# A change to a kernel

A Trainium2 kernel in raw Bass. Each change is traced through the code before it is run; then its result is given, and at the end why.

## The inputs

From the reference program:

~~~python
D_MODEL = 1024
BATCH = 1
SEQ = 256
DEPTH = 1
CHUNK = 64
RNN_WIDTH = 1024
RNN_BLOCKS = 16
RNN_BLOCK_DIM = RNN_WIDTH // RNN_BLOCKS
CONV_WIDTH = 4
LRU_C = 8.0
FOX_HEADS = 16
FOX_HEAD_DIM = 64
FOX_WIDTH = FOX_HEADS * FOX_HEAD_DIM
QUERY_BLOCK = 128
N_BRANCHES = 2
IN_COLS = 2 * RNN_WIDTH + 3 * FOX_WIDTH + FOX_HEADS + N_BRANCHES * D_MODEL
N_EXPERTS = 32
TOP_K = 4
D_FF = 1024
SWIGLU_LIMIT = 7.0
SWIGLU_ALPHA = 1.702
RMS_EPS = 1e-6
kernel_name = "hybrid_rglru_fox_moe_block"
_drawn_inputs = setup_inputs
def setup_inputs(seed: int = 0) -> dict:
    key = jax.random.key(seed)
    ks = jax.random.split(key, 24)
    f32 = jnp.float32
    nrm = lambda k, shape, scale: jax.random.normal(k, shape, f32) * scale
    u = jax.random.uniform(ks[9], (RNN_WIDTH,), f32, 0.9, 0.999)
    sig_l = u ** (1.0 / LRU_C)
    lru_lambda = jnp.log(sig_l) - jnp.log1p(-sig_l)
    return {
        "x": nrm(ks[0], (BATCH, SEQ, D_MODEL), 1.0),
        "g_mix": 1.0 + nrm(ks[1], (D_MODEL,), 0.02),
        "w_in": nrm(ks[2], (D_MODEL, IN_COLS), D_MODEL ** -0.5),
        "conv_w": nrm(ks[3], (CONV_WIDTH, RNN_WIDTH), CONV_WIDTH ** -0.5),
        "conv_b": nrm(ks[4], (RNN_WIDTH,), 0.01),
        "w_rg": nrm(ks[5], (RNN_BLOCKS, RNN_BLOCK_DIM, RNN_BLOCK_DIM), RNN_BLOCK_DIM ** -0.5),
        "b_rg": nrm(ks[6], (RNN_WIDTH,), 0.01),
        "w_ig": nrm(ks[7], (RNN_BLOCKS, RNN_BLOCK_DIM, RNN_BLOCK_DIM), RNN_BLOCK_DIM ** -0.5),
        "b_ig": nrm(ks[8], (RNN_WIDTH,), 0.01),
        "lru_lambda": lru_lambda,
        "b_f": 2.0 + nrm(ks[10], (FOX_HEADS,), 0.1),
        "w_lru_out": nrm(ks[11], (RNN_WIDTH, D_MODEL), RNN_WIDTH ** -0.5),
        "w_fox_out": nrm(ks[12], (FOX_WIDTH, D_MODEL), FOX_WIDTH ** -0.5),
        "w_o": nrm(ks[13], (D_MODEL, D_MODEL), D_MODEL ** -0.5),
        "g_ffn": 1.0 + nrm(ks[14], (D_MODEL,), 0.02),
        "w_router": nrm(ks[15], (D_MODEL, N_EXPERTS), D_MODEL ** -0.5),
        "b_router": nrm(ks[16], (N_EXPERTS,), 0.01),
        "w_gate_up": nrm(ks[17], (N_EXPERTS, D_MODEL, 2 * D_FF), D_MODEL ** -0.5),
        "b_gate_up": nrm(ks[18], (N_EXPERTS, 2 * D_FF), 0.01),
        "w_down": nrm(ks[19], (N_EXPERTS, D_FF, D_MODEL), D_FF ** -0.5),
        "b_down": nrm(ks[20], (N_EXPERTS, D_MODEL), 0.01),
        "g_final": 1.0 + nrm(ks[21], (D_MODEL,), 0.02),
    }
def setup_inputs(seed=0):
    import zlib
    import numpy as np
    out = dict(_drawn_inputs(seed))
    spreads = {}
    factors = {'b_rg': 26.616, 'b_ig': 25.74, 'b_gate_up': 8.0, 'b_down': 8.0, 'g_final': 20.972}
    for name, (base, spread) in spreads.items():
        noise = np.random.default_rng([zlib.crc32(name.encode()), seed]).standard_normal(out[name].shape)
        drawn = base * np.exp(spread * noise) if base else spread * noise
        out[name] = __import__('jax').numpy.asarray(drawn.astype(out[name].dtype))
    for name, factor in factors.items():
        out[name] = (out[name] * factor).astype(out[name].dtype)
    return out
~~~

## The kernel

This version passes the check below. Parts that the changes do not touch are left out, as marked.

~~~python
import math
from contextlib import ExitStack
import numpy as np
import concourse.bass as bass
from concourse import mybir
F32 = mybir.dt.float32
F32R = mybir.dt.float32r
I32 = mybir.dt.int32
ALU = mybir.AluOpType
ACT = mybir.ActivationFunctionType
AX = mybir.AxisListType
P = 128
S, D = 256, 1024
TT = S // P
KT = D // P
HEADS, HD = 16, 64
F_REST, F_ROWS = 96, 112
N_EXP, TOP_K, FF = 32, 4, 1024
# ... lines 19 to 24 left out
CC = 256
CHUNK = 2048
MIX_RING = 8
SLOTS = 64
ROUNDS = S // SLOTS
PAIRS = N_EXP // 2
GU_CHUNKS, DN_CHUNKS = KT, KT // 2
EXP_CHUNKS = GU_CHUNKS + DN_CHUNKS
ALL_CHUNKS = N_EXP * EXP_CHUNKS
C_LRU, C_K, C_Q, C_V, C_LG, C_GL, C_GF, C_WL, C_WF, C_WO = (4 * i for i in range(10))
MIX_CHUNKS = 40
W_IN_COL = {C_LRU: 0, C_K: 3072, C_Q: 2048, C_V: 4096, C_LG: 1024, C_GL: 5136, C_GF: 6160}
F_COL = 5120
assert MIX_CHUNKS % MIX_RING == 0
# ... lines 39 to 52 stand in the diff
def hybrid_block(nc, x, g_mix, w_in, conv_w, conv_b, w_rg, b_rg, w_ig, b_ig, lru_lambda, b_f,
                 w_lru_out, w_fox_out, w_o, g_ffn, w_router, b_router, w_gate_up, b_gate_up,
                 w_down, b_down, g_final, out):
    ctx = ExitStack()
    with ctx:
# ... lines 58 to 60 left out
            return ctx.enter_context(nc.psum_tensor(name, [P, 512], F32))
        def sem(name):
            return ctx.enter_context(nc.semaphore(name))
        def alias(name, shape, dt, at):
# ... lines 65 to 71 stand in the diff
            at = where[0]
            where[0] += n
            return at
# ... lines 75 to 96 stand in the diff
        y_lo = alias("y_lo", [P, KT, S], F32R, i_at)
        LG = alias("LG", [P, KT, S], F32, lg_at)
        Q = alias("Q", [P, KT, S], F32, q_at)
        K = alias("K", [P, KT, S], F32, k_at)
        V = alias("V", [P, TT, D], F32, v_at)
# ... lines 102 to 114 stand in the diff
        same_half = sb("same_half", [P, P])
        rows = sb("rows", [NVEC, P])
        vec = sb("vec", [P, NVEC + KT])
        wr_at = room("wr_room", 4 * KT * N_EXP)
        wr = alias("wr", [P, KT, N_EXP], F32, wr_at)
        neg8 = sb("neg8", [F_ROWS, HEADS])
        neg8_r = sb("neg8_r", [F_ROWS, HEADS], F32R)
# ... lines 122 to 124 left out
        bf = sb("bf", [F_ROWS, 1])
# ... lines 126 to 133 left out
        wf = flat(V)[:, 0:KT * F_ROWS].rearrange("p (k n) -> p k n", k=KT)
        fz = flat(LG)[0:F_ROWS, 0:2048].rearrange("p (n s) -> p n s", n=8)
        cumf = fz[:, 7, :]
        cumf_part = alias("cumf_part", [F_ROWS, S], F32R, lg_at + 5 * 4 * S)
        hT32 = I
        mult = flat(lru_pad)[:, 0:2048].rearrange("p (j s) -> p j s", j=KT)
        xs = flat(K).rearrange("p (t d) -> p t d", t=TT)
        a_sq = flat(GL)[:, 0:2048].rearrange("p (j s) -> p j s", j=KT)
        mg = XC
        tmp = GL[:, 0:2, :]
# ... lines 144 to 156 stand in the diff
        bgu_raw, bdn_raw = raw[:, 0:1024], raw[:, 1024:1536]
        bgu = alias("bgu", [P, 1024], F32R, probs_at)
# ... lines 159 to 166 stand in the diff
        actT = gate.rearrange("p (j h s) -> p j h s", h=2, s=SLOTS)
        actT_late = alias("actT_late", [P, 512], F32, bias_at)[:, :].rearrange("p (j h s) -> p j h s", h=2, s=SLOTS)
        Y = flat(x_sb)[:, 1536:2048]
# ... lines 170 to 172 left out
        selW = alias("selW", [P, TT, 2, P], F32, bias_at)
        onehot = alias("onehot", [P, 2, P], F32R, wr_at)
        EW = N_EXP + TOP_K
        lg, rep, top8, msk, expw = (sb(n, [P, TT, w]) for n, w in (("lg", EW), ("rep", EW), ("top8", 8), ("msk", N_EXP), ("expw", N_EXP)))
        tri, ones = (alias(n, [P, P], F32, at)[:, :] for n, at in (("tri", bias_at), ("ones", bias_at + 4 * P)))
# ... lines 178 to 180 left out
        g4 = alias("g4", [4, 2 * P], F32, lg_at)
        gain = vec[:, V_GFFN:V_GFFN + KT].rearrange("p (i m) -> p m i", i=2)
        nothing = stat[:, 68:69]
        pj = [bank("pj0"), bank("pj1")]
        acc_pair = [ctx.enter_context(nc.psum_tensor(n, [P, 1024], F32)) for n in ("s", "pt")]
        ps, (pt, po) = ([both[:, 0:512], both[:, 512:1024]] for both in acc_pair)
        ga, gb = bank("ga"), bank("gb")
        ob = [po, ga]
# ... lines 189 to 195 stand in the diff
        ident_ready, pick_ready, causal_ready, neg8_ready, iota_ready, f_zeroed, tri_ready, ones_ready, gatew_zeroed = (
            sem(n) for n in ("ident_ready", "pick_ready", "causal_ready", "neg8_ready", "iota_ready", "f_zeroed", "tri_ready", "ones_ready",
                             "gatew_zeroed"))
        gp_step, act_step, dve_step = sem("gp_step"), sem("act_step"), sem("dve_step")
        chunk_done = sem("chunk_done")
        hi_ready, lo_front_ready, lo_back_ready = sem("hi_ready"), sem("lo_front_ready"), sem("lo_back_ready")
        act_evac, dve_evac = sem("act_evac"), sem("dve_evac")
        hT32_ready, hT_hi_ready, hT_lo_ready = sem("hT32_ready"), sem("hT_hi_ready"), sem("hT_lo_ready")
        y_hi_ready, y_lo_ready, o_hi_ready, o_lo_ready, m_hi_ready, m_lo_ready = (
            sem(n) for n in ("y_hi_ready", "y_lo_ready", "o_hi_ready", "o_lo_ready", "m_hi_ready", "m_lo_ready"))
        eps_ready, sumsq_ready, rms_ready, xs_ready, vec_psum, vec_ready, hT_psum, wr_ready = (
# ... lines 207 to 212 stand in the diff
        lam_abs, lam_exp, gelu_ready, gl_ready, gf_ready, ylru_ready, scans_done, merged_ready = (
            sem(n) for n in ("lam_abs", "lam_exp", "gelu_ready", "gl_ready", "gf_ready", "ylru_ready", "scans_done", "merged_ready"))
        f_psum, f_exp, cum_ready, s_psum, logits_ready, exp_ready, p_ready, pt_psum, pt_ready, o_psum, o_evac = (
            sem(n) for n in ("f_psum", "f_exp", "cum_ready", "s_psum", "logits_ready", "exp_ready", "p_ready", "pt_psum",
                             "pt_ready", "o_psum", "o_evac"))
        sumsq2, sumsq2_ready, rms2, rs2_ready, bgu_part_ready, bgu_split, rest_row_ready, h2T_psum, h2T_ready, router_psum, neg_top, exp_top, mask_ready, pos_psum = (
            sem(n) for n in ("sumsq2", "sumsq2_ready", "rms2", "rs2_ready", "bgu_part_ready", "bgu_split", "rest_row_ready", "h2T_psum", "h2T_ready", "router_psum", "neg_top",
                             "exp_top", "mask_ready", "pos_psum"))
        comb_ready, maxp_ready, maxT_psum, flag_ready = (
            sem(n) for n in ("comb_ready", "maxp_ready", "maxT_psum", "flag_ready"))
        sel_ready, selw_ready, onehot_ready, gathered, hga_ready, hgb_ready, gate_ready, up_ready, sig_ready, glu_ready, act_ready = (
            sem(n) for n in ("sel_ready", "selw_ready", "onehot_ready", "gathered", "hga_ready", "hgb_ready", "gate_ready",
                             "up_ready", "sig_ready", "glu_ready", "act_ready"))
        selw_transposed, selwt_ready, act_transposed, actT_ready, y_ready, scattered = (
            sem(n) for n in ("selw_transposed", "selwt_ready", "act_transposed", "actT_ready", "y_ready",
# ... lines 228 to 240 left out
        def _(sp):
            for t in range(TT):
                sp.dma_start(x_sb[:, t, :], x[0, t * P:(t + 1) * P, :]).then_inc(x_loaded[t], 16)
            def piece_src(e, m):
                if m < GU_CHUNKS // 2:
                    return w_gate_up[bass.ds(e, 1), 2 * m * P:2 * (m + 1) * P, :].rearrange("e (p i) n -> p (e i n)", i=2)
                j = m - GU_CHUNKS // 2
                return w_down[bass.ds(e, 1), 4 * j * P:4 * (j + 1) * P, :].rearrange("e (p i) n -> p (e i n)", i=4)
            def chunk_src(e, c):
                return piece_src(e, c // 2)[:, c % 2 * CHUNK:(c % 2 + 1) * CHUNK]
            def mix_split(c):
# ... lines 252 to 275 stand in the diff
                    for r0 in (0, F_REST):
                        sp.dma_start(wf[:, :, r0:r0 + HEADS], w_in[:, F_COL:F_COL + HEADS].rearrange("(k p) n -> p k n", p=P)).then_inc(small_loaded, 16)
                        sp.dma_start(bf[r0:r0 + HEADS, :], b_f.rearrange("(h a) -> h a", a=1)).then_inc(small_loaded, 16)
                    sp.dma_start(wr[:, :, :].rearrange("p (m i) n -> p m (i n)", i=2),
# ... lines 280 to 286 stand in the diff
                sp.dma_start(mix[c % MIX_RING].rearrange("p (k n) -> p k n", k=KT),
                             mixer_chunk_src(c)).then_inc(mix_loaded[c % MIX_RING], 16)
                if c == 7:
                    sp.wait_ge(gatew_zeroed, 1)
                    for w, bd in ((w_rg, wrg_bd), (w_ig, wig_bd)):
# ... lines 292 to 306 stand in the diff
            with sp.If(over > 0):
                sp.wait_ge(chunk_done, MIX_CHUNKS + ALL_CHUNKS)
                with sp.Fori(1, ROUNDS) as r:
# ... lines 310 to 316 stand in the diff
                    sp.wait_ge(final_ready, 2 * t + h + 1)
                    sp.dma_start(out[0, t * P:(t + 1) * P, h * 512:(h + 1) * 512],
                                 yo[:, t, h * 512:(h + 1) * 512]).then_inc(out_stored, 16)
            sp.wait_ge(out_stored, 16 * TT * 2)
        @block.gpsimd
        def _(g):
            steps = [0]
            def link(ins):
                steps[0] += 1
                ins.then_inc(gp_step, 1)
                g.wait_ge(gp_step, steps[0])
# ... lines 328 to 367 left out
        def _(act):
            steps = [0]
            def link(ins):
                steps[0] += 1
                ins.then_inc(act_step, 1)
                act.wait_ge(act_step, steps[0])
# ... lines 374 to 401 left out
            def after_chunk(c):
                if c + 2 < MIX_CHUNKS:
                    split(c + 2)
                if c < C_WL:
                    evac(c)
            def first_tap(c):
                act.wait_ge(pad_ready, 1)
                act.wait_ge(act_evac, c + 1)
                for j in (2 * c, 2 * c + 1):
                    act.activation(XC[:, j, :], lru_pad[:, j, 0:S], ACT.Identity, scale=vec[:, V_CONVW + j:V_CONVW + j + 1],
                                   bias=vec[:, V_CONVB + j:V_CONVB + j + 1]).then_inc(tap_ready, 1)
            split(0)
            act.wait_ge(vec_ready, 1)
            for b in range(4):
                act.wait_ge(hT_psum, b + 1)
                for j in (2 * b, 2 * b + 1):
                    ins = act.activation(hT_hi[:, j, :], xT_bank[b][:, j % 2 * S:(j % 2 + 1) * S], ACT.Identity,
                                         scale=vec[:, V_GMIX + j:V_GMIX + j + 1])
# ... lines 420 to 426 left out
            for j in range(KT):
                act.activation(hT32[:, j, :], xT_bank[j // 2][:, j % 2 * S:(j % 2 + 1) * S], ACT.Identity,
                               scale=vec[:, V_GMIX + j:V_GMIX + j + 1]).then_inc(hT32_ready, 1)
# ... lines 430 to 435 left out
            link(act.activation(fz[:, 0, :], ga[0:F_ROWS, 0:S], ACT.Identity, bias=bf[:, 0:1]))
            link(act.activation(fz[:, 1, :], fz[:, 0, :], ACT.Abs))
            act.activation(fz[:, 2, :], fz[:, 1, :], ACT.Exp, scale=-1.0).then_inc(f_exp, 1)
            act.wait_ge(lam_abs, 1)
            act.activation(lam[:, 1, :], lam[:, 0, :], ACT.Exp, scale=-1.0).then_inc(lam_exp, 1)
            for j in range(KT):
                after_chunk(C_K + j)
                act.wait_ge(gates_psum, j + 1)
                b = (ga, gb)[j % 2]
                act.activation(R[:, j, :], b[:, 0:S], ACT.Sigmoid, bias=vec[:, V_BRG + j:V_BRG + j + 1]).then_inc(ri_ready, 1)
# ... lines 446 to 457 stand in the diff
                        n = 2 * (s % 2) + q
                        act.activation(L[:, s % 2, lo:hi], L[:, s % 2, lo:hi], ACT.Exp, scale=1 / math.sqrt(HD),
                                       bias=stat[:, 8 + n:9 + n], accum_out=stat[:, 12 + n:13 + n]).then_inc(exp_ready, 1)
                if s % 2 == 0 and s >= 4:
# ... lines 462 to 468 stand in the diff
                    act.wait_ge(act_evac, C_LG + 4)
                    act.activation(LG[:, :, :], LG[:, :, :], ACT.Gelu_apprx_tanh).then_inc(gelu_ready, 1)
                if s == 10:
                    act.wait_ge(ylru_ready, 1)
                    act.wait_ge(scans_done, 1)
                    act.activation(y_hi[:, :, :], XC[:, :, :], ACT.Identity).then_inc(y_hi_ready, 1)
# ... lines 475 to 477 left out
                if s == 16:
                    act.wait_ge(act_evac, C_GF + 4)
                    act.activation(GF[:, :, :], GF[:, :, :], ACT.Sigmoid).then_inc(gf_ready, 1)
                    act.wait_ge(o_evac, 6)
                    act.activation(hT_hi[:, 0:6, :], Q[:, 0:6, :], ACT.Identity).then_inc(o_hi_ready, 1)
            act.wait_ge(o_psum, HEADS)
            act.activation(Q[:, KT - 1, :], ob[1][:, 0:S], ACT.Identity).then_inc(o_evac, 1)
            act.wait_ge(o_evac, KT)
            act.activation(hT_hi[:, 6:8, :], Q[:, 6:8, :], ACT.Identity).then_inc(o_hi_ready, 1)
# ... lines 487 to 498 stand in the diff
                    split(C_WO + c + 2)
                act.wait_ge(dve_evac, C_WO - C_WL + c + 1)
                for t in range(TT):
# ... lines 502 to 505 left out
                if c == 2:
                    act.wait_ge(late_loaded, 128)
                    act.wait_ge(rest_row_ready, 4)
                    act.activation(bgu_part[:, :], bgu_raw, ACT.Identity, scale=rest_row[:, 0:1]).then_inc(bgu_part_ready, 1)
                    act.activation(bdn_part[:, :], bdn_raw, ACT.Identity, scale=rest_row[:, 0:1]).then_inc(bgu_part_ready, 1)
# ... lines 511 to 525 left out
            def hg_copy(p):
                act.wait_ge(gathered, p * 2 + 1)
                for k in range(KT // 2):
                    ins = act.activation(hg[:, k, :, :], ga[:, k * P:(k + 1) * P].rearrange("p (i s) -> p i s", i=2), ACT.Identity,
                                         scale=gain[:, k // 2, k % 2:k % 2 + 1])
# ... lines 531 to 587 left out
        def _(dve):
            v = nc.vector
            steps = [0]
            def link(ins):
                steps[0] += 1
                ins.then_inc(dve_step, 1)
                dve.wait_ge(dve_step, steps[0])
# ... lines 595 to 612 left out
            def split_lower(c):
                dve.wait_ge(hi_ready, c + 1)
                src = mix[c % MIX_RING].rearrange("p (k n) -> p k n", k=KT)
                for half, ready in ((slice(0, KT // 2), lo_front_ready), (slice(KT // 2, KT), lo_back_ready)):
                    v.tensor_tensor(w_lo[c % 2][:, half, :], src[:, half, :], w_hi[c % 2][:, half, :].bitcast(F32),
                                    ALU.subtract).then_inc(ready, 1)
# ... lines 619 to 682 left out
            v.tensor_tensor(wr_rows, wr_rows, gain.unsqueeze(3).broadcast_to([P, KT // 2, 2, N_EXP]), ALU.mult).then_inc(wr_ready, 1)
            split_lower(10)
            half_log1p_end(fz[:, 3, :], fz[:, 4, :], fz[:, 5, :])
            split_lower(11)
            link(v.tensor_scalar(fz[:, 3, :], fz[:, 0, :], 0.0, None, ALU.min))
            link(v.scalar_tensor_tensor(fz[:, 4, :], fz[:, 5, :], -2.0, fz[:, 3, :], ALU.mult, ALU.add))
            link(v.memset(fz[:, 6, :], 1.0))
            link(v.tensor_tensor_scan(cumf, fz[:, 6, :], fz[:, 4, :], 0.0, ALU.mult, ALU.add))
# ... lines 691 to 697 stand in the diff
            decay(6)
            split_lower(13)
            decay(7)
            dve.wait_ge(cum_ready, 1)
            def merge_lru(c):
                dve.wait_ge(gl_ready, 1)
                dve.wait_ge(chunk_done, C_WL + c + 1)
                v.tensor_tensor(mg[:, 2 * c:2 * c + 2, :], pj[c % 2][:, :].rearrange("p (a s) -> p a s", a=2),
                                GL[:, 2 * c:2 * c + 2, :], ALU.mult).then_inc(dve_evac, 1)
            for s in range(HEADS + 2):
# ... lines 708 to 719 left out
                if s < HEADS:
# ... lines 721 to 723 left out
                    link(v.tensor_tensor(L[:, s % 2, :], ps[s % 2][:, 0:3 * P], causal[:, :], ALU.add))
                    n = 2 * (s % 2)
                    link(v.reduce_max(stat[:, 24:25], L[:, s % 2, 0:P], AX.X))
                    link(v.reduce_max(stat[:, 25:26], L[:, s % 2, P:3 * P], AX.X))
                    v.tensor_scalar(stat[:, 8 + n:10 + n], stat[:, 24:26], -1.0 / math.sqrt(HD), None,
                                    ALU.mult).then_inc(logits_ready, 1)
# ... lines 730 to 752 stand in the diff
                    dve.wait_ge(gelu_ready, 1)
                    v.tensor_tensor(XC[:, :, :], XC[:, :, :], LG[:, :, :], ALU.mult).then_inc(ylru_ready, 1)
                if s == 11:
                    dve.wait_ge(ylru_ready, 1)
                    dve.wait_ge(y_hi_ready, 1)
                    v.tensor_tensor(y_lo[:, :, :], XC[:, :, :], y_hi[:, :, :].bitcast(F32), ALU.subtract).then_inc(y_lo_ready, 1)
# ... lines 759 to 761 left out
            split_lower(31)
            merge_lru(1)
            dve.wait_ge(o_hi_ready, 2)
            v.tensor_tensor(hT_lo[:, 6:8, :], Q[:, 6:8, :], hT_hi[:, 6:8, :].bitcast(F32), ALU.subtract).then_inc(o_lo_ready, 1)
# ... lines 766 to 772 stand in the diff
                                GF[:, 2 * c:2 * c + 2, :], ALU.mult).then_inc(dve_evac, 1)
# ... lines 774 to 784 stand in the diff
                if C_WO + c + 2 < MIX_CHUNKS:
                    split_lower(C_WO + c + 2)
                dve.wait_ge(chunk_done, C_WO + c + 1)
                v.tensor_tensor(as_read(x2[:, :, c * CC:(c + 1) * CC]), x_sb[:, :, c * CC:(c + 1) * CC].rearrange("q t (n i) -> q t n i", i=2),
                                pj[c % 2][:, :].rearrange("q (t n i) -> q t n i", t=TT, i=2), ALU.add).then_inc(dve_evac, 1)
# ... lines 790 to 792 left out
            v.tensor_reduce(stat[:, 20:22], stat[:, 48:56].rearrange("p (t c) -> p t c", t=TT), AX.X, ALU.add).then_inc(sumsq2_ready, 1)
# ... lines 794 to 926 left out
        def _(pe):
            mm = nc.tensor.matmul
# ... lines 929 to 935 left out
            for j in range(KT):
                for t in range(TT):
                    if j == 0:
                        pe.wait_ge(xs_ready, t + 1)
                    c0 = S * (j % 2) + t * P
                    last = nc.tensor.transpose((ps[0], ps[1], pt, po)[j // 2][:, c0:c0 + P], xs[:, t, j * P:(j + 1) * P], ident[:, :])
                if j % 2:
                    last.then_inc(hT_psum, 1)
            def free_pj(c):
                if c - 2 >= C_WL:
                    pe.wait_ge(dve_evac, c - 1 - C_WL)
                elif c >= 2:
                    pe.wait_ge(act_evac, c - 1)
            def chunk(c):
                g = c // 4 * 4
                b = c % 2
                a_hi, a_lo = (y_hi, y_lo) if g in (C_WL, C_WO) else (hT_hi, hT_lo)
                pe.wait_ge(hi_ready, c + 1)
                pe.wait_ge(lo_front_ready, c + 1)
                free_pj(c)
                for a in range(2):
# ... lines 957 to 972 stand in the diff
                for n, (w, x_) in enumerate(((w_hi, hT_hi), (w_lo, hT_hi), (w_hi, hT_lo))):
                    for a in range(2):
                        for k in range(KT):
# ... lines 976 to 983 left out
                            last = mm((pj[0], gb)[a][:, 0:S], w[0][:, k, a * P:(a + 1) * P], x_[:, k, :],
                                      start=(n == 0 and k == 0), stop=(n == 2 and k == KT - 1))
                last.then_inc(chunk_done, 1)
# ... lines 987 to 992 left out
            for k in range(KT):
                last = mm(ga[0:F_ROWS, 0:S], wf[:, k, :], hT32[:, k, :], start=(k == 0), stop=(k == KT - 1))
            last.then_inc(f_psum, 1)
            for j in range(KT):
# ... lines 997 to 1004 left out
                b = (ga, gb)[j % 2]
                mm(b[:, 0:S], wrg_bd[:, j, :], XC[:, j, :], start=True, stop=True)
                mm(b[:, S:2 * S], wig_bd[:, j, :], XC[:, j, :], start=True, stop=True).then_inc(gates_psum, 1)
            for s in range(HEADS + 2):
                if s < HEADS and s % 2 == 0:
                    if s == 0:
                        pe.wait_ge(cum_ready, 1)
                    if s % 4 == 0:
                        pe.wait_ge(act_evac, C_Q + s // 4 + 1)
# ... lines 1014 to 1027 stand in the diff
                    pe.wait_ge(y_hi_ready, 1)
                    pe.wait_ge(y_lo_ready, 1)
                chunk(C_V + s)
                if 1 <= s <= HEADS:
# ... lines 1032 to 1034 left out
                    for b in range(3):
                        last = nc.tensor.transpose(pt[:, b * P:(b + 1) * P], L[:, (s - 1) % 2, b * P:(b + 1) * P], ident[:, :])
                    last.then_inc(pt_psum, 1)
                if s >= 3 and s % 2:
# ... lines 1039 to 1046 left out
                    for q, t, start in ((0, 0, True), (1, 0, True), (1, 1, False)):
                        for i in range(2):
                            last = mm(ob[j % 2][HD * i:HD * (i + 1), q * P:(q + 1) * P],
# ... lines 1050 to 1116 left out
            def gate_up(i, chunk_at, pair=None):
                for b in range(2):
                    mm(pj[b][:, :], onehot[:, i, :], bgu[:, b * 512:(b + 1) * 512], start=True, stop=False)
                for c in range(GU_CHUNKS):
# ... lines 1121 to 1123 left out
                    for q in range(4):
                        h = SLOTS * (q % 2)
                        last = mm(pj[q // 2][h:h + SLOTS, :], hg[:, c, i, :], w[:, q * 512:(q + 1) * 512],
                                  start=False, stop=(c == GU_CHUNKS - 1))
                    last.then_inc(chunk_done, 1)
            def transpose_selW():
                for i in range(2):
                    for t in range(TT):
                        last = nc.tensor.transpose(pj[1][:, (i * TT + t) * P:(i * TT + t + 1) * P], selW[:, t, i, :], ident[:, :])
                last.then_inc(selw_transposed, 1)
            def transpose_act():
                for j in range(4):
                    last = nc.tensor.transpose(pj[0][:, j * P:(j + 1) * P],
                                               up.rearrange("p (r i) -> p i r", i=4)[:, j, :], ident[:, :])
                last.then_inc(act_transposed, 1)
            def down(i, chunk_at, actT=actT):
                mm(gb[:, :], onehot[:, i, :], bdn[:, :], start=True, stop=False)
                for c in range(DN_CHUNKS):
                    w = chunk_at(GU_CHUNKS + c)
                    for a in range(2):
                        f = 2 * c + a
                        for q in range(2):
                            h = SLOTS * q
                            last = mm(gb[h:h + SLOTS, :], actT[:, f % 4, f // 4, :],
                                      w[:, a * D + q * 512:a * D + (q + 1) * 512], start=False, stop=(f == KT - 1))
                    last.then_inc(chunk_done, 1)
            def scatter(i, t, first=False):
                for q in range(2):
                    h = SLOTS * q
                    last = mm(acc[t][q][:, :], selWT[h:h + SLOTS, i, t * P:(t + 1) * P], Y[h:h + SLOTS, :],
                              start=first, stop=True, skip_group_check=True)
                last.then_inc(scattered, 1)
            pe.wait_ge(sel_ready, 1)
            gather_half(0)
# ... lines 1158 to 1166 stand in the diff
                    return chunk_of(n, c)
                if i == 0:
                    pe.wait_ge(hga_ready, p + 1)
# ... lines 1170 to 1218 left out
            with pe.If(over > 0):
                with pe.Fori(1, ROUNDS) as r:
                    with pe.Fori(0, PAIRS) as p:
                        pair = r * PAIRS + p
                        pe.wait_ge(sel_ready, pair + 1)
                        gather_half(0)
                        gather_half(1)
                        pe.wait_ge(hga_ready, pair + 1)
                        pe.wait_ge(hgb_ready, pair + 1)
                        pe.wait_ge(onehot_ready, pair + 1)
# ... lines 1229 to 1236 stand in the diff
                                pe.wait_ge(selw_ready, pair + 1)
                                transpose_selW()
                            transpose_act()
                            pe.wait_ge(actT_ready, n + 1)
                            pe.wait_ge(selwt_ready, pair + 1)
# ... lines 1242 to 1246 left out
_INS = ["x", "g_mix", "w_in", "conv_w", "conv_b", "w_rg", "b_rg", "w_ig", "b_ig", "lru_lambda", "b_f", "w_lru_out",
        "w_fox_out", "w_o", "g_ffn", "w_router", "b_router", "w_gate_up", "b_gate_up", "w_down", "b_down", "g_final"]
def kernel(**inputs):
# ... lines 1250 to 1253 left out
    for name in _INS:
        a = np.ascontiguousarray(inputs[name])
        arrays[f"in_{name}"] = a
        args.append(nc.dram_tensor(f"in_{name}", a.shape, mybir.dt.from_np(a.dtype), kind="ExternalInput").ap())
# ... lines 1258 to 1261 left out
~~~

## The check

Each version is built for the chip and then run in the instruction-level simulator with its race detector on. The run must end, and the outputs must be finite and agree with the reference within bounds. A version can fail by a data race, a semaphore race, a deadlock, NaN or inf, wrong values, a read of memory that it has not written, or a refusal by the build. The simulator fills memory that was never written with NaN and refuses most reads of bytes that still belong to an earlier tile.

## Change 1, to the kernel above

~~~diff
--- before.py
+++ after.py
@@ -39,14 +39,31 @@
 ORDER = [(e, c) for e in range(N_EXP - 2) for c in range(EXP_CHUNKS)]
 ORDER += [(e, c) for lo, hi in ((0, GU_CHUNKS), (GU_CHUNKS, EXP_CHUNKS)) for e in (N_EXP - 2, N_EXP - 1) for c in range(lo, hi)]
 PLACE = {ec: q for q, ec in enumerate(ORDER)}
-N_SLOTS = 23
 SCRATCH = 1024
-SLOT_OF = [q % N_SLOTS for q in range(ALL_CHUNKS)]
-USER_BEFORE, USES, LAST_USER = [], [], {}
-for _q, _s in enumerate(SLOT_OF):
-    USER_BEFORE.append(LAST_USER.get(_s))
-    USES.append(SLOT_OF[:_q + 1].count(_s))
-    LAST_USER[_s] = _q
+N_PLACES = 23
+PAIR_AT = [1, 3, 5, 7, 9, 21, 19, 11, 13, 15, 17]
+QUAD_AT = [7, 19, 11, 15, 1]
+FIRST = [0] + [p + i for p in PAIR_AT for i in range(2)]
+QUAD_FROM, QUAD_TO = EXP_CHUNKS * 8, EXP_CHUNKS * (N_EXP - 2)
+def plan():
+    loads = [(h, 1, p) for h, p in enumerate(FIRST)] + [(N_PLACES, 1, 0)]
+    for turn, h in enumerate(range(N_PLACES + 1, QUAD_FROM, 2)):
+        loads.append((h, 2, PAIR_AT[turn % len(PAIR_AT)]))
+    for turn, h in enumerate(range(QUAD_FROM, ALL_CHUNKS, 4)):
+        p = QUAD_AT[turn % len(QUAD_AT)]
+        loads += [(h, 4, p)] if h < QUAD_TO else [(h, 2, p), (h + 2, 2, p + 2)]
+    h, _, p = loads.pop()
+    return loads + [(h, 1, p), (h + 1, 1, p + 1)]
+LOADS = plan()
+AFTER, COUNT, LOAD_OF, PLACE_OF, TOTAL = [], [], {}, {}, [0] * N_PLACES
+_last = {}
+for _i, (_h, _n, _p) in enumerate(LOADS):
+    AFTER.append(max((_last.get(_p + _m, -1) for _m in range(_n))))
+    TOTAL[_p] += 1
+    COUNT.append(TOTAL[_p])
+    for _m in range(_n):
+        _last[_p + _m] = _h + _m
+        LOAD_OF[_h + _m], PLACE_OF[_h + _m] = _i, _p + _m
 EARLY = {20: 0, 24: 1, 32: 2, 36: 3}
 NVEC = 72
 V_GMIX, V_CONVW, V_CONVB, V_BRG, V_BIG, V_LAM, V_GFFN = 0, 8, 40, 48, 56, 64, 72
@@ -65,7 +82,7 @@
             return nc.alloc_sbuf_tensor_at(name, shape, dt, offset=at)
         BUF = 4 * CHUNK
         PADDED = 4 * KT * (S + CONV - 1)
-        slab_bytes = 24 * BUF + PADDED
+        slab_bytes = 25 * BUF + PADDED
         sb("slab", [P, slab_bytes // 4])
         where = [nc.sbuf_base - slab_bytes]
         def take(n=BUF):
@@ -75,22 +92,23 @@
         def room(name, n):
             sb(name, [P, n // 4])
             return nc.sbuf_base - n
-        mix_at = [take() for _ in range(MIX_RING)]
+        in_order = ["spare", "spare2", "lg", "k", "v", "q", "mix0", "mix1", "mix2", "mix3", "mix4", "xc", "mix7",
+                    "whi0", "wlo0", "r", "i", "whi1", "wlo1", "mix5", "mix6", "hl", "lp"]
+        place_at = [take(PADDED if n == "lp" else BUF) for n in in_order]
+        at = dict(zip(in_order, place_at))
+        mix_at = [at[f"mix{i}"] for i in range(MIX_RING)]
         mix = [alias(f"mix{i}", [P, CHUNK], F32, at) for i, at in enumerate(mix_at)]
-        whi_at, wlo_at = zip(*((take(), take()) for _ in range(2)))
+        whi_at, wlo_at = ([at[f"{n}{i}"] for i in range(2)] for n in ("whi", "wlo"))
         w_hi = [alias(f"w_hi{i}", [P, KT, CC], F32R, at) for i, at in enumerate(whi_at)]
         w_lo = [alias(f"w_lo{i}", [P, KT, CC], F32R, at) for i, at in enumerate(wlo_at)]
-        k_at, lg_at = take(), take()
-        q_at, v_at = take(), take()
-        hl_at, xc_at = take(), take()
-        lp_at, spare_at = take(PADDED), take()
+        k_at, lg_at, q_at, v_at, hl_at, xc_at, lp_at = (at[n] for n in ("k", "lg", "q", "v", "hl", "xc", "lp"))
         hh_at, x_at = take(), take()
         x_sb = alias("x_sb", [P, TT, D], F32, x_at)
         hT_hi = alias("hT_hi", [P, KT, S], F32R, hh_at)
         hT_lo = alias("hT_lo", [P, KT, S], F32R, hl_at)
         lru_pad = alias("lru_pad", [P, KT, S + CONV - 1], F32, lp_at)
         XC = alias("XC", [P, KT, S], F32, xc_at)
-        r_at, i_at = take(), take()
+        r_at, i_at = at["r"], at["i"]
         R = alias("R", [P, KT, S], F32, r_at)
         I = alias("I", [P, KT, S], F32, i_at)
         y_hi = alias("y_hi", [P, KT, S], F32R, r_at)
@@ -102,13 +120,12 @@
         gl_at = take()
         GL = alias("GL", [P, KT, S], F32, gl_at)
         GF = alias("GF", [P, KT, S], F32, lp_at)
-        spare2_at = room("spare2", BUF)
         probs_at = room("probs", 2 * 4 * 2 * 3 * P)
         L = alias("L", [P, 2, 3 * P], F32, probs_at)
         PT = alias("PT", [P, 2, 3 * P], F32, probs_at + 4 * 2 * 3 * P)
-        bias_at = room("bias", 4 * 3 * P + 4 * S)
+        bias_at = room("bias", 2 * 4 * 3 * P)
         causal = alias("causal", [P, 3 * P], F32, bias_at)
-        cumf_r = alias("cumf_r", [F_ROWS, S], F32R, bias_at + 4 * 3 * P)
+        cumf_r = alias("cumf_r", [F_ROWS, 3 * P], F32R, bias_at + 4 * 3 * P)
         ident = sb("ident", [P, P])
         pick = sb("pick", [P, N_EXP + 2])
         rest_row = sb("rest_row", [P, 1])
@@ -144,13 +161,14 @@
         x2 = alias("x2", [P, TT, D], F32, hh_at)
         def as_read(t):
             return t.rearrange("q t (i n) -> q t n i", i=2)
-        slot_at = [spare_at, spare2_at, lg_at, k_at, v_at, q_at, *mix_at[0:5], hl_at, lp_at, mix_at[5], mix_at[6], xc_at, mix_at[7],
-                   whi_at[0], wlo_at[0], r_at, i_at, whi_at[1], wlo_at[1]]
-        assert len(slot_at) == N_SLOTS
-        slot = [alias(f"slot{i}", [P, CHUNK], F32, at) for i, at in enumerate(slot_at)]
-        END_SLOT = ALL_CHUNKS % N_SLOTS
-        assert END_SLOT >= EXP_CHUNKS
-        yo = slot[END_SLOT + 1].rearrange("p (t d) -> p t d", t=TT)
+        assert [place_at[p] for p in FIRST] == [at[n] for n in (
+            "spare", "spare2", "lg", "k", "v", "q", "mix0", "mix1", "mix2", "mix3", "mix4", "hl", "lp", "mix5", "mix6", "xc",
+            "mix7", "whi0", "wlo0", "r", "i", "whi1", "wlo1")]
+        slot = [alias(f"slot{i}", [P, CHUNK], F32, p) for i, p in enumerate(place_at)]
+        pairs = {i: alias(f"pair{i}", [P, 2 * CHUNK], F32, place_at[i]) for i in sorted({p for _, n, p in LOADS if n == 2})}
+        quads = {i: alias(f"quad{i}", [P, 4 * CHUNK], F32, place_at[i]) for i in QUAD_AT}
+        spill = 7
+        yo = slot[5].rearrange("p (t d) -> p t d", t=TT)
         def h2T_at(k):
             return x_sb[:, k % 2, k // 2 * S:(k // 2 + 1) * S]
         raw = alias("raw", [P, 1536], F32, probs_at)
@@ -159,8 +177,8 @@
         bdn = alias("bdn", [P, 512], F32R, probs_at + 4 * 1024)
         bgu_part = alias("bgu_part", [P, 1024], F32R, gl_at + 4 * 1024)
         bdn_part = alias("bdn_part", [P, 512], F32R, gl_at + 4 * 512)
-        gfin_b = slot[END_SLOT][:, 0:D]
-        junk = [slot[END_SLOT][:, D:2 * D], yo[:, 1, :]]
+        gfin_b = slot[0][:, 0:D]
+        junk = [slot[0][:, D:2 * D], yo[:, 1, :]]
         gate = flat(x_sb)[:, 0:512]
         sig = flat(x_sb)[:, 512:1024]
         up = flat(x_sb)[:, 1024:1536]
@@ -189,7 +207,7 @@
         xT_bank = [ps[0], ps[1], pt, po]
         acc = [[ps[0], ps[1]], [pt, po]]
         mix_loaded = [sem(f"mix{i}_loaded") for i in range(MIX_RING)]
-        loaded = [sem(f"slot{i}_loaded") for i in range(N_SLOTS)]
+        loaded = [sem(f"slot{i}_loaded") for i in range(N_PLACES)]
         x_loaded = [sem(f"x{t}_loaded") for t in range(TT)]
         rows_loaded, gatew_loaded, small_loaded, late_loaded, gfin_loaded = (
             sem(n) for n in ("rows_loaded", "gatew_loaded", "small_loaded", "late_loaded", "gfin_loaded"))
@@ -207,6 +225,7 @@
             sem(n) for n in ("eps_ready", "sumsq_ready", "rms_ready", "xs_ready", "vec_psum", "vec_ready", "hT_psum",
                              "wr_ready"))
         tap_ready = sem("tap_ready")
+        wf_half = sem("wf_half")
         pad_ready, conv_even, conv_ready, gates_psum, ri_ready, loga_ready, tanh_ready, a_ready, mult2_ready, mult_ready = (
             sem(n) for n in ("pad_ready", "conv_even", "conv_ready", "gates_psum", "ri_ready", "loga_ready", "tanh_ready", "a_ready",
                              "mult2_ready", "mult_ready"))
@@ -252,24 +271,32 @@
                 sp.wait_ge(lo_front_ready, c + 1)
                 sp.wait_ge(lo_back_ready, c + 1)
             free_after = {mix_at[i]: (lambda c=MIX_CHUNKS - MIX_RING + i: mix_split(c)) for i in range(MIX_RING)}
-            free_after[spare_at] = free_after[spare2_at] = lambda: None
+            free_after[at["spare"]] = free_after[at["spare2"]] = lambda: None
             free_after[lg_at] = lambda: sp.wait_ge(ylru_ready, 1)
             free_after[k_at] = lambda: sp.wait_ge(s_psum, HEADS)
             free_after[v_at] = lambda: sp.wait_ge(o_psum, HEADS)
             free_after[q_at] = lambda: (sp.wait_ge(o_hi_ready, 2), sp.wait_ge(o_lo_ready, 2))
             free_after[hl_at] = lambda: sp.wait_ge(chunk_done, C_WF + 4)
-            free_after[lp_at] = lambda: sp.wait_ge(merged_ready, 4)
-            free_after[xc_at] = lambda: (sp.wait_ge(m_hi_ready, 4), sp.wait_ge(m_lo_ready, 4))
+            free_after[lp_at] = lambda: sp.wait_ge(merged_ready, 5)
+            free_after[xc_at] = lambda: (sp.wait_ge(m_hi_ready, 5), sp.wait_ge(m_lo_ready, 5))
             free_after[whi_at[0]] = free_after[wlo_at[0]] = lambda: sp.wait_ge(chunk_done, MIX_CHUNKS - 1)
-            for at in (r_at, i_at, whi_at[1], wlo_at[1]):
-                free_after[at] = lambda: sp.wait_ge(chunk_done, MIX_CHUNKS)
-            def load_expert_chunk(q):
-                s = SLOT_OF[q]
-                if USER_BEFORE[q] is None:
-                    free_after[slot_at[s]]()
+            for last_used in (r_at, i_at, whi_at[1], wlo_at[1]):
+                free_after[last_used] = lambda: sp.wait_ge(chunk_done, MIX_CHUNKS)
+            def load_expert(load):
+                h, n, p = LOADS[load]
+                e, c = ORDER[h]
+                if AFTER[load] < 0:
+                    free_after[place_at[p]]()
                 else:
-                    sp.wait_ge(chunk_done, MIX_CHUNKS + USER_BEFORE[q] + 1)
-                sp.dma_start(slot[s][:, :], chunk_src(*ORDER[q])).then_inc(loaded[s], 16)
+                    sp.wait_ge(chunk_done, MIX_CHUNKS + AFTER[load] + 1)
+                if n == 1:
+                    sp.dma_start(slot[p][:, :], chunk_src(e, c)).then_inc(loaded[p], 16)
+                elif n == 2:
+                    sp.dma_start(pairs[p][:, :], piece_src(e, c // 2)).then_inc(loaded[p], 16)
+                else:
+                    src = w_gate_up[bass.ds(e, 1), c * P:(c + 4) * P, :] if c < GU_CHUNKS else w_down[bass.ds(e, 1), :, :]
+                    sp.dma_start(quads[p][:, :].rearrange("p (m x) -> p m x", m=2),
+                                 src.rearrange("e (m p i) n -> p (e m) (i n)", m=2, p=P)).then_inc(loaded[p], 16)
             for c in range(MIX_CHUNKS):
                 if c == 4:
                     sp.wait_ge(f_zeroed, 2)
@@ -280,7 +307,7 @@
                                  w_router.rearrange("(m p i) n -> p m (i n)", p=P, i=2)).then_inc(small_loaded, 16)
                     sp.dma_start(brt[:, :], b_router.rearrange("(a n) -> a n", a=1).broadcast_to([P, N_EXP])).then_inc(small_loaded, 16)
                 if c in EARLY:
-                    load_expert_chunk(EARLY[c])
+                    load_expert(EARLY[c])
                 if c >= MIX_RING:
                     sp.wait_ge(lo_front_ready, c - MIX_RING + 1)
                     sp.wait_ge(lo_back_ready, c - MIX_RING + 1)
@@ -292,15 +319,15 @@
                         heads = w.rearrange("(j two) i o -> two i j o", two=2)
                         for h in range(2):
                             sp.dma_start(bd[HD * h:HD * h + HD, :, HD * h:HD * h + HD], heads[h]).then_inc(gatew_loaded, 16)
-            load_expert_chunk(len(EARLY))
+            load_expert(len(EARLY))
             for i in range(4):
                 sp.dma_start(bgu_raw[i * N_EXP:(i + 1) * N_EXP, :].rearrange("e (q n) -> e q n", q=2),
                              b_gate_up.rearrange("e (q h n) -> h e q n", q=2, h=2)[i // 2]).then_inc(late_loaded, 16)
             for i in range(4):
                 sp.dma_start(bdn_raw[i * N_EXP:(i + 1) * N_EXP, :], b_down[:, i // 2 * 512:(i // 2 + 1) * 512]).then_inc(late_loaded, 16)
-            for q in range(len(EARLY) + 1, ALL_CHUNKS):
-                load_expert_chunk(q)
-            sp.wait_ge(chunk_done, MIX_CHUNKS + LAST_USER[END_SLOT] + 1)
+            for load in range(len(EARLY) + 1, len(LOADS)):
+                load_expert(load)
+            sp.wait_ge(chunk_done, MIX_CHUNKS + N_PLACES + 1)
             sp.dma_start(gfin_b, g_final.rearrange("(a n) -> a n", a=1).broadcast_to([P, D])).then_inc(gfin_loaded, 16)
             sp.wait_ge(flag_ready, 1)
             over = sp.value_load(flag_i[0:1, 0:1], min_val=0, max_val=1)
@@ -310,7 +337,7 @@
                     with sp.Fori(0, N_EXP) as e:
                         for c in range(EXP_CHUNKS):
                             sp.wait_ge(chunk_done, r * ALL_CHUNKS + e * EXP_CHUNKS + (MIX_CHUNKS + c - EXP_CHUNKS + 1))
-                            sp.dma_start(slot[c][:, :], chunk_src(e, c)).then_inc(loaded[c], 16)
+                            sp.dma_start(slot[spill + c][:, :], chunk_src(e, c)).then_inc(loaded[spill + c], 16)
             sp.end_ifs()
             for t in range(TT):
                 for h in range(2):
@@ -446,12 +473,14 @@
                 act.activation(I[:, j, :], b[:, S:2 * S], ACT.Sigmoid, bias=vec[:, V_BIG + j:V_BIG + j + 1]).then_inc(ri_ready, 1)
             act.wait_ge(loga_ready, KT)
             act.activation(mult, R[:, :, :], ACT.Tanh).then_inc(tanh_ready, 1)
-            act.activation(a_sq, R[:, :, :], ACT.Exp, scale=2.0).then_inc(tanh_ready, 1)
-            act.wait_ge(tanh_ready, 2)
-            act.activation(R[:, :, :], R[:, :, :], ACT.Exp).then_inc(a_ready, 1)
             for s in range(HEADS + 2):
                 if s >= 1:
                     after_chunk(C_V - 1 + s)
+                if s == 1:
+                    act.activation(a_sq, R[:, :, :], ACT.Exp, scale=2.0).then_inc(tanh_ready, 1)
+                if s == 2:
+                    act.wait_ge(tanh_ready, 2)
+                    act.activation(R[:, :, :], R[:, :, :], ACT.Exp).then_inc(a_ready, 1)
                 if s < HEADS:
                     act.wait_ge(logits_ready, s + 1)
                     for q, (lo, hi) in enumerate(((0, P), (P, 3 * P))):
@@ -462,7 +491,7 @@
                     j = s // 2 - 2
                     act.wait_ge(o_psum, 2 * j + 2)
                     act.activation(Q[:, j, :], ob[j % 2][:, 0:S], ACT.Identity).then_inc(o_evac, 1)
-                if s == 2:
+                if s == 3:
                     act.wait_ge(mult2_ready, 1)
                     act.activation(mult, mult, ACT.Sqrt, scale=-1.0).then_inc(mult_ready, 1)
                 if s == 8:
@@ -487,12 +516,14 @@
             for c in range(C_V + HEADS + 1, C_WF):
                 after_chunk(c)
             act.wait_ge(y_lo_ready, 1)
-            for j in range(4):
-                if j < 3:
-                    after_chunk(C_WF + j)
+            for j in range(3):
+                after_chunk(C_WF + j)
                 act.wait_ge(chunk_done, C_WF + j + 1)
                 act.wait_ge(merged_ready, j + 1)
                 act.activation(y_hi[:, 2 * j:2 * j + 2, :], mg[:, 2 * j:2 * j + 2, :], ACT.Identity).then_inc(m_hi_ready, 1)
+            for j in (KT - 2, KT - 1):
+                act.wait_ge(merged_ready, j - 2)
+                act.activation(y_hi[:, j, :], mg[:, j, :], ACT.Identity).then_inc(m_hi_ready, 1)
             after_chunk(C_WF + 3)
             for c in range(4):
                 if C_WO + c + 2 < MIX_CHUNKS:
@@ -691,7 +722,8 @@
             link(v.tensor_scalar(cumf_part[:, :], cumf, rest_row[0:F_ROWS, 0:1], None, ALU.mult))
             dve.wait_ge(neg8_ready, 1)
             link(v.tensor_copy(neg8_r[:, :], neg8[:, :]))
-            v.tensor_tensor(cumf_r[:, :], cumf, cumf_part[:, :].bitcast(F32), ALU.subtract).then_inc(cum_ready, 1)
+            link(v.tensor_tensor(cumf_r[:, P:], cumf, cumf_part[:, :].bitcast(F32), ALU.subtract))
+            v.tensor_tensor(cumf_r[:, 0:P], cumf[:, 0:P], cumf_part[:, 0:P].bitcast(F32), ALU.subtract).then_inc(cum_ready, 1)
             for j in range(6):
                 decay(j)
             split_lower(12)
@@ -730,23 +762,23 @@
                     dve.wait_ge(logits_ready, s + 1)
                 if s >= 1:
                     split_lower(C_V + 1 + s)
-                if s == 0:
+                if s == 1:
                     dve.wait_ge(tanh_ready, 2)
                     v.scalar_tensor_tensor(mult, a_sq, 1.0, mult, ALU.add, ALU.mult).then_inc(mult2_ready, 1)
-                if s == 1:
+                if s == 2:
                     dve.wait_ge(ri_ready, 2 * KT)
                     dve.wait_ge(conv_ready, KT)
                     link(v.tensor_tensor(I[:, :, :], I[:, :, :], XC[:, :, :], ALU.mult))
-                if s == 3:
+                if s == 4:
                     dve.wait_ge(mult_ready, 1)
                     link(v.tensor_tensor(I[:, :, :], I[:, :, :], mult, ALU.mult))
-                if 4 <= s <= 7:
+                if 5 <= s <= 8:
                     dve.wait_ge(a_ready, 1)
-                    for j in (2 * s - 8, 2 * s - 7):
+                    for j in (2 * s - 10, 2 * s - 9):
                         ins = v.tensor_tensor_scan(XC[:, j, :], R[:, j, :], I[:, j, :], 0.0, ALU.mult, ALU.add)
                         if j < KT - 1:
                             link(ins)
-                    if s == 7:
+                    if s == 8:
                         ins.then_inc(scans_done, 1)
                 if s == 9:
                     dve.wait_ge(scans_done, 1)
@@ -766,7 +798,7 @@
             for c in range(2, 4):
                 split_lower(C_WL + c + 2)
                 merge_lru(c)
-            for c in range(4):
+            for c in range(3):
                 dve.wait_ge(gf_ready, 1)
                 dve.wait_ge(chunk_done, C_WF + c + 1)
                 v.tensor_tensor(tmp, pj[c % 2][:, :].rearrange("p (a s) -> p a s", a=2),
@@ -774,11 +806,22 @@
                 dve.wait_ge(dve_evac, 4 + c + 1)
                 v.tensor_tensor(mg[:, 2 * c:2 * c + 2, :], mg[:, 2 * c:2 * c + 2, :], tmp, ALU.add).then_inc(merged_ready, 1)
                 dve.wait_ge(merged_ready, c + 1)
-                if c < 3:
-                    split_lower(C_WF + c + 2)
+                split_lower(C_WF + c + 2)
                 dve.wait_ge(m_hi_ready, c + 1)
                 v.tensor_tensor(y_lo[:, 2 * c:2 * c + 2, :], mg[:, 2 * c:2 * c + 2, :],
                                 y_hi[:, 2 * c:2 * c + 2, :].bitcast(F32), ALU.subtract).then_inc(m_lo_ready, 1)
+            for j in (KT - 2, KT - 1):
+                if j == KT - 2:
+                    dve.wait_ge(wf_half, 1)
+                    link(v.tensor_tensor(tmp[:, 0, :], pj[1][:, 0:S], GF[:, j, :], ALU.mult))
+                else:
+                    dve.wait_ge(chunk_done, C_WF + 4)
+                    v.tensor_tensor(tmp[:, 1, :], gb[:, 0:S], GF[:, j, :], ALU.mult).then_inc(dve_evac, 1)
+                    dve.wait_ge(dve_evac, 8)
+                v.tensor_tensor(mg[:, j, :], mg[:, j, :], tmp[:, j % 2, :], ALU.add).then_inc(merged_ready, 1)
+                dve.wait_ge(merged_ready, j - 2)
+                dve.wait_ge(m_hi_ready, j - 2)
+                v.tensor_tensor(y_lo[:, j, :], mg[:, j, :], y_hi[:, j, :].bitcast(F32), ALU.subtract).then_inc(m_lo_ready, 1)
             split_lower(C_WO + 1)
             link(v.memset(lg[:, :, 0:TOP_K], BIG))
             for c in range(4):
@@ -957,16 +1000,18 @@
                     for k in range(KT):
                         if a == 0 and k == KT // 2:
                             pe.wait_ge(lo_back_ready, c + 1)
-                        if c == C_WO and a == 0 and k % 2 == 0:
-                            pe.wait_ge(m_hi_ready, k // 2 + 1)
-                            pe.wait_ge(m_lo_ready, k // 2 + 1)
+                        if c == C_WO and a == 0 and (k % 2 == 0 or k == KT - 1):
+                            pe.wait_ge(m_hi_ready, k // 2 + 1 + k // (KT - 1))
+                            pe.wait_ge(m_lo_ready, k // 2 + 1 + k // (KT - 1))
                         for n, (w, x_) in enumerate(((w_hi, a_hi), (w_hi, a_lo), (w_lo, a_hi))):
                             if g in (C_V, C_WO):
                                 lhs, rhs = x_[:, k, a * P:(a + 1) * P], w[b][:, k, :]
                             else:
                                 lhs, rhs = w[b][:, k, a * P:(a + 1) * P], x_[:, k, :]
-                            last = mm(pj[b][:, a * S:(a + 1) * S], lhs, rhs, start=(k == 0 and n == 0),
-                                      stop=(k == KT - 1 and n == 2))
+                            to = gb[:, 0:S] if c == C_WF + 3 and a else pj[b][:, a * S:(a + 1) * S]
+                            last = mm(to, lhs, rhs, start=(k == 0 and n == 0), stop=(k == KT - 1 and n == 2))
+                    if c == C_WF + 3 and a == 0:
+                        last.then_inc(wf_half, 1)
                 last.then_inc(chunk_done, 1)
             def first_chunk():
                 pe.wait_ge(hi_ready, 1)
@@ -1014,14 +1059,14 @@
                     if s >= 2:
                         pe.wait_ge(logits_ready, s)
                     j = s // 2
+                    for h in range(2):
+                        mm(ps[h][:, 0:3 * P], neg8_r[:, s + h:s + h + 1].broadcast_to([F_ROWS, P]), cumf_r[:, :],
+                           start=True, stop=False)
                     for q, (c0, n) in enumerate(((0, P), (P, 2 * P))):
                         for h in range(2):
                             r0 = HD * h
-                            mm(ps[h][:, c0:c0 + n], Q[r0:r0 + HD, j, q * P:(q + 1) * P], K[r0:r0 + HD, j, 0:n],
-                               start=True, stop=False)
-                        for h in range(2):
-                            last = mm(ps[h][:, c0:c0 + n], neg8_r[:, s + h:s + h + 1].broadcast_to([F_ROWS, P]), cumf_r[:, 0:n],
-                                      start=False, stop=True)
+                            last = mm(ps[h][:, c0:c0 + n], Q[r0:r0 + HD, j, q * P:(q + 1) * P], K[r0:r0 + HD, j, 0:n],
+                                      start=False, stop=(q == 1))
                             if q == 1:
                                 last.then_inc(s_psum, 1)
                 if C_V + s == C_WL:
@@ -1158,9 +1203,12 @@
             gather_half(1)
             pe.wait_ge(bgu_split, 1)
             def chunk_of(n, c):
-                q = PLACE[n, c]
-                pe.wait_ge(loaded[SLOT_OF[q]], 16 * USES[q])
-                return slot[SLOT_OF[q]][:, :]
+                h = PLACE[n, c]
+                load = LOAD_OF[h]
+                if h == LOADS[load][0]:
+                    pe.wait_ge(loaded[PLACE_OF[h]], 16 * COUNT[load])
+                first, n_halves, p = LOADS[load]
+                return (None, slot, pairs, None, quads)[n_halves][p][:, bass.ts(h - first, CHUNK)]
             for n in range(N_EXP - 1):
                 p, i = divmod(n, 2)
                 def chunk_at(c):
@@ -1229,8 +1277,8 @@
                         for i in range(2):
                             n = r * N_EXP + p * 2 + i
                             def chunk_at(c):
-                                pe.wait_ge(loaded[c], n * 16 + 16 * (SLOT_OF.count(c) - N_EXP + 1))
-                                return slot[c][:, :]
+                                pe.wait_ge(loaded[spill + c], n * 16 + 16 * (TOTAL[spill + c] - N_EXP + 1))
+                                return slot[spill + c][:, :]
                             gate_up(i, chunk_at)
                             pe.wait_ge(act_ready, n + 1)
                             if i == 0:
~~~

### Trace

1. Hunks in order.
- Plan: `SLOT_OF` gives way to `LOADS` of 1, 2 or 4 chunks, with `AFTER`, `COUNT`, `PLACE_OF`, `TOTAL`.
- The slab grows from 24 to 25 `BUF`, and `spare2` leaves its own room. The 23 places are laid out by `in_order`.
- `bias` grows from 2560 to 3072 bytes, and `cumf_r` becomes `[F_ROWS, 384]`.
- `slot`, `pairs`, `quads`, `spill = 7`; `yo` on slot 5; `gfin_b` and `junk[0]` on slot 0.
- New semaphore `wf_half`.
- SP: `load_expert`; the waits on `merged_ready`, `m_hi_ready` and `m_lo_ready` go to 5; the `gfin_b` wait changes; spill loads use slots 7 to 18.
- ACT: `a_sq` at s=1, Exp of `R` at s=2, Sqrt at s=3; the last merge is split per j.
- DVE: two writes of `cumf_r`; the LRU steps move one s later; the last merge reads `pj[1]` and `gb`.
- PE: chunk 35 sends its second half to `gb`; the bias matmul opens the score group; `chunk_of` and the spill waits change.

2. Space. Takes: 22 `BUF` plus `PADDED` for the places, then `hh`, `x`, `gl`, giving 25 `BUF` plus `PADDED`. Net growth is 512 bytes, and the total cannot be formed from the printed lines. `lp` is place 22, the last, so pair 21 and quad 19 (19 to 22) are contiguous.

3. The assert. `FIRST` = 0,1,2,3,4,5,6,7,8,9,10,21,22,19,20,11,...,18. Place 21 is `hl`, 22 `lp`, 19 `mix5`, 20 `mix6`, 11 `xc`, 12 `mix7`, 13 to 18 `whi0,wlo0,r,i,whi1,wlo1`. This matches the asserted list. In `mix = [... for i, at in ...]` the name `at` is local to the comprehension, and the SP loop is renamed `last_used`, so the dict survives.

4. Plan by hand. h=0..22 are singles with `AFTER` -1, and h=23 goes to place 0 with `AFTER` 0. Pairs cover h=24..94, 36 turns; h=24 is expert 2, c=0, so c is even and `piece_src(e, c // 2)` holds chunks c and c+1. Quads start at h=96 (expert 8, c=0), so c is 0, 4 or 8. For c=4, rows 512..1023 split as `(m p i)` with i=2 give pieces 2 and 3. For c=8, `w_down` has i=4, and `(i n)` is 4096 wide, equal to `x`. From h=360 the turns are 66..71, with p = 19, 11, 15, 1, 7, 19. The order there is e30 c0..7, e31 c0..7, e30 c8..11, e31 c8..11, so no pair straddles two experts. The last pair (382, place 21) becomes singles on 21 and 22.

5. Can a load wait on a chunk that is not yet loaded? `AFTER` is always an earlier h, and loads issue in h order. First quad: h=96 on places 7..10, whose last users are turns 25 and 26 (h=74..77), so it waits for `chunk_done` 118. `chunk_done` counts in `ORDER`, as `USER_BEFORE` already assumed. Each reuse of `loaded[p]` waits for the previous load's chunk to be consumed, so only one DMA per semaphore is in flight. `chunk_of` waits only on the first chunk of a load, and the later chunks follow it on PE.

6. End buffers. Place 0 is last used by h=23, and `gfin_b` waits for 40+23+1=64. Places 5 and 6 appear in no quad (7-10, 19-22, 11-14, 15-18, 1-4); their last use is turn 35, h=94, well before the final stage. The spill slots 7..18 miss both 0 and 5.

7. Spill wait. For r=1, n=32, the wait is 512 + 16·(TOTAL−31) = 16·(TOTAL+1), one load above the static total. The SP wait for r=1, e=0 follows `chunk_done` 424, so all static chunks are consumed first.

8. `cumf_r` layout. Columns 128..383 take `cumf` 0..255 and columns 0..127 take `cumf` 0..127, which matches score columns c0=0, n=128 and c0=128, n=256. All 384 columns are written as F32R under that name. The first write is linked, so `cum_ready` covers both. Offset 1536 plus 1536 bytes fills the 3072-byte room exactly.

9. Score accumulation. The Trainium skill, "PSUM — Partial Sum Buffer", states that a first matmul clears the written-bits of the bank on the 32-partition quadrants it writes and sets those of its own columns there, and later matmuls add where bits are set. The bias matmul with `start=True` writes columns 0..383 on 128 partitions of `ps[h]`, and both QK matmuls add on top. The page warns of two row tiles writing one bank. Previously the 64-row QK and the 112-row bias matmul already shared `ps[h]` in sequence, and h=0 and h=1 still use separate banks. `s_psum` stays on the q=1 matmul of each head. The overwrite still follows `logits_ready` ≥ s.

10. ACT/DVE shift. ACT s=1 runs `after_chunk(C_V)` and then `a_sq`; DVE s=1 waits `tanh_ready` 2 after `logits_ready` 2 and `split_lower(14)`. ACT's `after_chunk(12)` needs chunk 12, whose lower split DVE issues before its loop. ACT s=2 needs chunk 13 (split 13, also before the loop) and releases `a_ready`. ACT s=3 needs `mult2_ready` from DVE s=1, and DVE s=4 needs `mult_ready`. The waits at the top of the DVE trips, lines 708 to 719, are left out. No cycle appears in the printed waits. `scans_done` now comes at s=8, before DVE s=9 and ACT s=10 wait for it.

11. Does the later `a_sq` or `mult` collide with `GL` or `GF`? `GL` is evacuated from chunk 20 at ACT s=9, after PE chunk 20, which needs `split_lower(20)` at DVE s=7, after the s=1 read. `GF` (on `lp`) is written from chunk 24, after DVE s=11, past the s=4 read of `mult`.

12. Last merge. `gb` was last read by the gate sigmoids, which DVE covered with `ri_ready` 16 at s=2, long before `split_lower(35)` lets PE start chunk 35. DVE reads `pj[1]` after `wf_half` while PE writes `gb`, a different bank. `dve_evac` counts: 4 from `merge_lru`, 3 from c=0..2, then 8 from the `gb` read. `free_pj(37)` needs 37−1−28=8, which follows the linked `pj[1]` read. `merged_ready` and `m_hi_ready` reach 4 at j=6 and 5 at j=7, matching `j - 2`. PE waits 4 at k=6 and 3+1+1=5 at k=7.

13. `tmp[:, 0, :]` at j=6 follows the `merged_ready` 3 wait. ACT's write of `y_hi` 6 and 7 follows `y_lo_ready` and `merged_ready` 4, downstream of chunk 31, the last reader of the old `y_hi`. `after_chunk(35)` comes after ACT j=7 and splits chunk 37 into `w_hi[1]`; `merged_ready` 5 implies `chunk_done` 36, so chunk 35 has finished reading it.

14. Weighing. No printed count, index or bank fails. The riskiest new access is DVE's read of `pj[1]` halfway through chunk 35, closed by `dve.wait_ge(wf_half, 1)` and by sending the second half to `gb`. Next is the quad overwrite, closed by the `AFTER` wait. The remaining risk lies in left-out lines. The forecast is a pass.

Verdict before the run: it passes the check (chance of passing: 77 in 100).

### Result

The version passed the check.

## Why change 1 passed

A near version read memory that it had not written, or went out of bounds:

~~~text
RuntimeError: Attempt to read data for sbuf tensor slot1_84 (id: 61) accessed memory that's potentially conflicting with
  - pair1_106 (line 82, 
~~~

From that version to this one:

~~~diff
--- before.py
+++ after.py
@@ -1208,5 +1208,6 @@
                 if h == LOADS[load][0]:
                     pe.wait_ge(loaded[PLACE_OF[h]], 16 * COUNT[load])
-                return slot[PLACE_OF[h]][:, :]
+                first, n_halves, p = LOADS[load]
+                return (None, slot, pairs, None, quads)[n_halves][p][:, bass.ts(h - first, CHUNK)]
             for n in range(N_EXP - 1):
                 p, i = divmod(n, 2)
~~~

The easiest place to break was the name under which expert weights are read. `load_expert` now writes one range of SBUF through three aliases: `slot[p]`, `pairs[p]` and `quads[p]`. The deciding rule comes from the check and the message: the simulator refuses most reads through one tensor of bytes last written through another.

The line that holds is in `chunk_of`: `(None, slot, pairs, None, quads)[n_halves][p][:, bass.ts(h - first, CHUNK)]`. It picks the alias that the load wrote, by `n_halves` 1, 2 or 4, and slices out the chunk.

The near version returned `slot[PLACE_OF[h]][:, :]`. The first pair load is h=24 (expert 2, c=0) at `PAIR_AT[0]` = 1, written through `pairs[1]`. PE then read `slot[1]`, and the message names `slot1_84` conflicting with `pair1_106`. That this was h=24 is likely; the message gives no chunk.

In the kernel before the change, reading through `slot` was safe because every load wrote `slot[s]`. The new single and spill loads also write and read `slot`.

Both aliases start at `place_at[1]`, so the near version addresses the same bytes behind the same wait. On a chip it is likely harmless; not run.

The trace in hindsight. Steps 4 to 7 and 12 carried the forecast; their counts recompute (118, 64, 424, `dve_evac` 8, waits of 4 and 5). The trace never checked the risk that the near version exposes: step 5 examined the waits in `chunk_of` but not that the read alias matches the written one, and step 14 ranked `pj[1]` first.

Step 10 and step 12's "last read by the gate sigmoids" rested on left-out lines; the pass settles them for the simulator, along with step 2's space total. Step 9 closed the row-tile question partly on what the old code did, and it stays open for the chip.

To carry over. When a change adds wider aliases over existing SBUF buffers and loads through them, check that each reader uses the alias that last wrote those bytes, as well as the address and the semaphore wait.
